# A change to a kernel

A Trainium2 kernel in Tile. Each change is traced through the code before it is run; then its result is given, and at the end why.

## The inputs

From the reference program:

~~~python
D_MODEL = 1024
BATCH = 1
SEQ = 2048
DEPTH = 1
DEC_BATCH = 8
DEC_SEQ = 8
PAST_LEN = 16384
PAGE_SIZE = 128
MIX_WIDTH = D_MODEL
HGRN_WIDTH = MIX_WIDTH // 2
CONV_WIDTH = MIX_WIDTH - HGRN_WIDTH
HGRN_HEAD_DIM = 128
HGRN_HEADS = HGRN_WIDTH // HGRN_HEAD_DIM
CONV_K = 3
D_FF = 4 * D_MODEL
CHUNK = 64
PROJ_WIDTH = 4 * HGRN_WIDTH + 3 * CONV_WIDTH
SPLITS = (HGRN_WIDTH, 2 * HGRN_WIDTH, 3 * HGRN_WIDTH, 4 * HGRN_WIDTH,
          4 * HGRN_WIDTH + CONV_WIDTH, 4 * HGRN_WIDTH + 2 * CONV_WIDTH)
ALPHA = float((2 * DEPTH) ** 0.25)
BETA = float((8 * DEPTH) ** -0.25)
LN_EPS = 1e-5
RMS_EPS = 1e-6
kernel_name = "hgrn2_shortconv_hybrid_step"
_first_inputs = setup_inputs
_narrow_inputs = setup_inputs
~~~

The reference program's inputs, by name, type and shape:

~~~text
x_prompt: float32 [1, 2048, 1024]
x_sample: float32 [8, 8, 1024]
state_hgrn: float32 [1, 8, 4, 128, 128]
state_conv: float32 [1, 8, 2, 512]
w_in: float32 [1, 1024, 3584]
lb_logits: float32 [1, 512]
conv_w: float32 [1, 3, 512]
onorm_g: float32 [1, 512]
w_out: float32 [1, 1024, 1024]
ln1_g: float32 [1, 1024]
ln1_b: float32 [1, 1024]
w_ff1: float32 [1, 1024, 4096]
w_ff2: float32 [1, 4096, 1024]
ln2_g: float32 [1, 1024]
ln2_b: float32 [1, 1024]
~~~

## The kernel

This version passes the check below.

~~~python
from contextlib import ExitStack
import numpy as np
import concourse.bass as bass
import concourse.tile as tile
from concourse import mybir
from concourse._compat import with_exitstack
F32 = mybir.dt.float32
F32R = mybir.dt.float32r
U8 = mybir.dt.uint8
AF = mybir.ActivationFunctionType
ALU = mybir.AluOpType
AX = mybir.AxisListType
P = 128
D = 1024
KT = D // P
SEQ = 2048
TB = 512
NB = SEQ // TB
NC = TB // P
NS = 64
SB = 1
NH = 4
NF = 32
FC = 4
ALPHA = float(2.0 ** 0.25)
LN_EPS = 1e-5
RMS_EPS = 1e-6
SLOT = TB + NS
NSLOT = 45
NCH = NF // FC
M_ORDER = (4, 5, 6, 7, 0, 1, 2, 3)
@with_exitstack
def hybrid_step(ctx, tc, a, o):
    nc = tc.nc
    v, s, g, te = nc.vector, nc.scalar, nc.gpsimd, nc.tensor
    cst = ctx.enter_context(tc.tile_pool(name="cst", bufs=1))
    pool = ctx.enter_context(tc.tile_pool(name="pool", bufs=1))
    psum = ctx.enter_context(tc.tile_pool(name="psum", bufs=8, space=bass.MemoryType.PSUM))
    count = [0]
    def new(shape, tag, bufs, dt=F32):
        count[0] += 1
        return pool.tile(list(shape), dt, tag=tag, bufs=bufs, name=f"{tag}{count[0]}")
    def S(shape=(P, SLOT), dt=F32):
        return new(shape, "S", NSLOT, dt)
    def TOK(dt=F32):
        return new((P, D), "tok", 8, dt)
    def SM(shape):
        return new(shape, "sm", 16)
    def SQ(shape):
        return new(shape, "sq", 10)
    def PS(shape=(P, 512)):
        count[0] += 1
        return psum.tile(list(shape), F32, tag="ps", bufs=8, name=f"ps{count[0]}")
    ident = cst.tile([P, P], F32, name="ident")
    masks = cst.tile([P, 5, NC * 64], U8, name="masks")
    smask = cst.tile([NS, 8], F32, name="smask")
    small = cst.tile([P, 36], F32, name="small")
    lnb = cst.tile([P, 4, D], F32, name="lnb")
    nhalf = cst.tile([P, NH], F32, name="nhalf")
    halo = cst.tile([P, 4, 2], F32, name="halo")
    lw = cst.tile([P, 6, NH], F32, name="lw")
    lbl, onorm, convw = small[:, 0:4], small[:, 4:8], small[:, 8:20]
    lngt, lnbt = small[:, 20:28], small[:, 28:36]
    lb, omlb = lw[:, 4, :], lw[:, 5, :]
    mask_f = S((P, 5, 64))
    def load_constants():
        nc.sync.dma_start(small, a["small"])
        nc.sync.dma_start(ident, a["ident"])
        nc.sync.dma_start(mask_f, a["masks"])
        nc.sync.dma_start(smask, a["smask"])
        g.memset(nhalf, -0.5)
        g.memset(halo, 0.0)
    def constants():
        v.tensor_reduce(lw[:, 0, :], lbl.unsqueeze(2), axis=AX.X, op=ALU.max)
        v.tensor_tensor(lw[:, 1, :], lbl, lw[:, 0, :], ALU.subtract)
        s.activation(lw[:, 2, :], lw[:, 1, :], AF.Exp)
        v.tensor_reduce(lw[:, 3, :], lw[:, 2, :].unsqueeze(2), axis=AX.X, op=ALU.add)
        v.reciprocal(lw[:, 0, :], lw[:, 3, :])
        v.tensor_tensor(lw[:, 1, :], lw[:, 2, :], lw[:, 0, :], ALU.mult)
        v.tensor_tensor(lb, lw[:, 1, :], lw[:, 1, :], ALU.subtract)
        v.tensor_scalar(omlb, lb, -1.0, 1.0, ALU.mult, ALU.add)
        v.tensor_copy(masks.rearrange("p l (c t) -> p l c t", c=NC),
                      mask_f.unsqueeze(2).to_broadcast([P, 5, NC, 64]))
    later = []
    def flush():
        while later:
            later.pop(0)()
    def split(hi, lo, src):
        s.activation(hi, src, AF.Copy)
        later.append(lambda: v.tensor_tensor(lo, src, hi.bitcast(F32), ALU.subtract))
    units, handles, stages = [], {}, {}
    at = {"dma": 0, "split": 0}
    def add_unit(src, scale=None, cols=D, use=None, spare=False):
        units.append((src, scale, cols, use, spare))
        return len(units) - 1
    def unit_dma():
        src, _, cols, _, _ = units[at["dma"]]
        st = TOK() if at["dma"] < 6 else new((P, D), "st", 3)
        nc.sync.dma_start(st[:, :cols], src)
        stages[at["dma"]] = st
        at["dma"] += 1
    def unit_split():
        i = at["split"]
        at["split"] += 1
        _, scale, _, use, spare = units[i]
        st = stages.pop(i)
        if use is not None:
            use(st)
            return
        wh = new((P, D), "wh", 4, F32R)
        if scale is None:
            s.activation(wh, st, AF.Copy)
        else:
            s.activation(wh, st, AF.Identity, scale=scale)
        def low():
            wl = TOK(F32R) if spare else new((P, D), "wl", 4, F32R)
            if scale is None:
                v.tensor_tensor(wl, st, wh.bitcast(F32), ALU.subtract)
            else:
                v.scalar_tensor_tensor(wl, st, scale, wh.bitcast(F32), ALU.mult, ALU.subtract)
            handles[i] = (wh, wl)
        later.append(low)
    def ahead(i):
        flush()
        while at["split"] < min(len(units), i):
            flush()
            if at["dma"] < min(len(units), at["split"] + 3):
                unit_dma()
            unit_split()
    def weights(i, kept=0):
        ahead(i + 4 - kept)
        return handles.pop(i)
    bg = []
    def pump():
        if bg:
            bg.pop(0)()
    def mm3(out, lh, ll, rh, rl, first, last):
        te.matmul(out, lh, rh, start=first, stop=False)
        te.matmul(out, lh, rl, start=False, stop=False)
        te.matmul(out, ll, rh, start=False, stop=last)
    def mm_pair(out, pair, rh, rl, first, last):
        te.matmul(out, pair, rh, start=first, stop=False)
        te.matmul(out, pair, rl, start=False, stop=last)
    def upper(bank):
        tmp = S((P, 512))
        s.activation(tmp[:NS], bank[NS:2 * NS, :], AF.Copy)
        return tmp[:NS]
    def ln_half(st, z, n, i):
        v.bn_stats(st[:n, 6 * i:6 * i + 6], z[:n, 512 * i:512 * i + 512])
    def ln_rstd(st, n):
        v.bn_aggr(st[:n, 12:14], st[:n, 0:12])
        v.tensor_scalar(st[:n, 14:15], st[:n, 13:14], LN_EPS, None, ALU.add)
        g.tensor_tensor(st[:n, 15:16], st[:n, 14:15], nhalf[:n, 0:1], ALU.pow)
    def ln_stats(z, n):
        st = SM((P, 17))
        for i in range(2):
            ln_half(st, z, n, i)
        ln_rstd(st, n)
        return st
    def layer_norm2(z, n, dst):
        st = [None]
        def a1():
            st[0] = ln_stats(z, n)
        def a2():
            v.scalar_tensor_tensor(z[:n], z[:n], st[0][:n, 12:13], lnb[:n, 2, :], ALU.subtract, ALU.mult)
        def a3():
            v.scalar_tensor_tensor(z[:n], z[:n], st[0][:n, 15:16], lnb[:n, 3, :], ALU.mult, ALU.add)
            nc.gpsimd.dma_start(dst, z[:n, :])
        return [a1, a2, a3]
    xt = [([], []) for _ in range(NB)]
    xpair = []
    plan = []
    def x_units(b):
        def use(st):
            for j in range(2):
                hi, lo = S((P, SLOT), F32R), S((P, SLOT), F32R)
                xt[b][0].append(hi)
                xt[b][1].append(lo)
                split(hi[:, 0:TB], lo[:, 0:TB], st[:, j * TB:(j + 1) * TB])
        def use_s(st):
            xpair.append(TOK(F32R))
            xp = xpair[0].rearrange("p (k t) -> p k t", t=P)
            split(xp[:, :, 0:NS], xp[:, :, NS:P], st[:, 0:KT * NS].rearrange("p (k t) -> p k t", t=NS))
            for k in range(KT):
                split(xt[b][0][k][:, TB:TB + NS], xt[b][1][k][:, TB:TB + NS], st[:, k * NS:(k + 1) * NS])
        return [(a["xt"][b, u], D, use) for u in range(4)] + ([(a["xst"], KT * NS, use_s)] if b == SB else [])
    def w_in(i):
        return add_unit(a["w_in"][i])
    for b in range(NB):
        pl = {}
        pl["m1"] = [w_in(0)]
        if b == 0:
            for src, cols, use in x_units(0):
                add_unit(src, cols=cols, use=use)
        pl["m1"] += [w_in(i) for i in (4, 1, 5, 2, 6, 3, 7)]
        pl["m2"] = [w_in(20 + i) for i in range(8)]
        pl["m3"] = [[w_in(8 + 3 * ct + j) for j in range(3)] for ct in range(4)]
        pl["tiles"] = [[0, 1], [2, 3, 4] if b == SB else [2, 3]]
        pl["m4"] = [[(m, add_unit(a["w_out"][m], scale=onorm[:, m:m + 1] if m < 4 else None)) for m in ms]
                    for ms in (M_ORDER, M_ORDER[:-2])]
        pl["nf"] = nf = 2 * FC + (2 if b == SB else 0)
        pl["f0"] = [[(f, add_unit(a["w_ff1"][f])) for f in range(n)] for n in (nf, nf - 2)]
        pl["ff"] = []
        nx = x_units(b + 1) if b + 1 < NB else []
        for c in range(NCH):
            row = []
            for k in range(4):
                u2 = add_unit(a["w_ff2"][c * 4 + k], spare=b == NB - 1 and c == NCH - 1 and k == 3)
                f = (c + 1) * FC + k
                u1 = add_unit(a["w_ff1"][f]) if nf <= f < NF else None
                if c >= NCH - 2 and nx:
                    src, cols, use = nx.pop(0)
                    add_unit(src, cols=cols, use=use)
                row.append((u2, u1))
            pl["ff"].append(row)
        for src, cols, use in nx:
            add_unit(src, cols=cols, use=use)
        plan.append(pl)
    for _ in range(6):
        unit_dma()
    load_constants()
    carry = None
    for b in range(NB):
        pl = plan[b]
        samp = b == SB
        ncols = TB + (NS if samp else 0)
        segs = [(0, 512)] if not samp else [(0, 256), (256, 320)]
        nt = NC + (1 if samp else 0)
        tsz = [P] * NC + ([NS] if samp else [])
        tcol = [c * P for c in range(nt)]
        if b == 0:
            while at["split"] < 7:
                if at["split"] >= 6:
                    unit_dma()
                unit_split()
                flush()
            constants()
        xh, xl = xt[b]
        qs, ks, fs, scs, kds = {}, {}, {}, {}, {}
        tot7 = SM((P, NH, NC))
        tot3 = SM((P, NH, 8)) if samp else None
        sscs, skds = {}, {}
        vg = {}
        gates, ready = [], []
        cath, catl = {}, {}
        def ptile(u):
            wh, wl = weights(u)
            banks = [PS() for _ in segs]
            for k in range(KT):
                for (c0, n), ps in zip(segs, banks):
                    mm3(ps[:, :n], wh[:, k * P:(k + 1) * P], wl[:, k * P:(k + 1) * P],
                        xh[k][:, c0:c0 + n], xl[k][:, c0:c0 + n], k == 0, k == KT - 1)
                if k == 3:
                    yield
            return banks
        def m1():
            for i in range(8):
                h, isf = i // 2, i % 2
                banks = yield from ptile(pl["m1"][i])
                if not isf:
                    q, sg = S(), S()
                    for (c0, n), ps in zip(segs, banks):
                        s.activation(sg[:, c0:c0 + n], ps[:, :n], AF.Sigmoid)
                    def silu(h=h, q=q, sg=sg, banks=banks):
                        for (c0, n), ps in zip(segs, banks):
                            v.tensor_tensor(q[:, c0:c0 + n], ps[:, :n], sg[:, c0:c0 + n], ALU.mult)
                        qs[h] = q
                    later.append(silu)
                else:
                    sp, sn = S(), S()
                    for (c0, n), ps in zip(segs, banks):
                        s.activation(sp[:, c0:c0 + n], ps[:, :n], AF.Sigmoid)
                        s.activation(sn[:, c0:c0 + n], ps[:, :n], AF.Sigmoid, scale=-1.0)
                    s.activation(sp[:, :ncols], sp[:, :ncols], AF.Identity, scale=omlb[:, h:h + 1],
                                 bias=lb[:, h:h + 1])
                    s.activation(sn[:, :ncols], sn[:, :ncols], AF.Copy, scale=omlb[:, h:h + 1])
                    fs[h], ks[h] = sp, sn
                    later.append(lambda h=h: ready.append(h))
                if b == 0 and i >= 4:
                    nc.sync.dma_start(lnb[:, i - 4, :], a["lnb"][:, i - 4, :])
                yield
        def m2():
            for part in range(2):
                banks = [PS() for _ in range(nt)]
                for u in range(4):
                    wh, wl = weights(pl["m2"][part * 4 + u])
                    for j in range(2):
                        k = 2 * u + j
                        for t in range(nt):
                            n = tsz[t]
                            cs = slice(tcol[t], tcol[t] + n)
                            rh, rl = wh[:, j * 512:(j + 1) * 512], wl[:, j * 512:(j + 1) * 512]
                            if t == NC:
                                mm_pair(banks[t], xpair[0][:, k * P:(k + 1) * P], rh, rl, k == 0, k == KT - 1)
                            else:
                                mm3(banks[t], xh[k][:, cs], xl[k][:, cs], rh, rl, k == 0, k == KT - 1)
                        yield
                for t in range(nt):
                    n = tsz[t]
                    if part == 0:
                        vg[t] = TOK()
                    z = vg[t][:n, part * 512:part * 512 + 512]
                    if t == NC:
                        up = upper(banks[t])
                        def gate_s(z=z, up=up, ps=banks[t], part=part):
                            if part == 0:
                                v.tensor_tensor(z, ps[:NS, :], up, ALU.add)
                                return
                            v.tensor_tensor(up, ps[:NS, :], up, ALU.add)
                            s.activation(z, up, AF.Sigmoid)
                            v.tensor_tensor(z, up, z, ALU.mult)
                            gates.append(True)
                        later.append(gate_s)
                    elif part == 0:
                        s.activation(vg[t][:n, 0:512], banks[t][:n, :], AF.Copy)
                    else:
                        s.activation(vg[t][:n, 512:1024], banks[t][:n, :], AF.Sigmoid)
                        def gate(z=vg[t][:n, 512:1024], ps=banks[t][:n, :]):
                            v.tensor_tensor(z, ps, z, ALU.mult)
                            gates.append(True)
                        later.append(gate)
            xpair.clear()
        ych, ycl = [], []
        ycp = S((P, 4, P), F32R) if samp else None
        def m3():
            for ct in range(4):
                w0, w1, w2 = (convw[:, ct * 3 + j:ct * 3 + j + 1] for j in range(3))
                banks = yield from ptile(pl["m3"][ct][0])
                cc = S()
                for (c0, n), ps in zip(segs, banks):
                    s.activation(cc[:, c0:c0 + n], ps[:, :n], AF.Copy)
                yield
                banks = yield from ptile(pl["m3"][ct][1])
                u = S()
                us = None
                v.tensor_copy(u[:, 0:2], halo[:, ct, :])
                for (c0, n), ps in zip(segs, banks):
                    m = min(n, TB - c0)
                    v.tensor_tensor(u[:, 2 + c0:2 + c0 + m], ps[:, :m], cc[:, c0:c0 + m], ALU.mult)
                    if m < n:
                        us = SQ((P, 8, 10))
                        nc.gpsimd.dma_start(us[:, :, 0:2], a["cbuf"][ct])
                        v.tensor_tensor(us[:, :, 2:10], ps[:, m:n].rearrange("p (b t) -> p b t", t=8),
                                        cc[:, TB:TB + NS].rearrange("p (b t) -> p b t", t=8), ALU.mult)
                v.tensor_copy(halo[:, ct, :], u[:, TB:TB + 2])
                t = S()
                s.activation(t[:, 0:TB], u[:, 0:TB], AF.Copy, scale=w0)
                def taps(t=t, u=u, us=us, w0=w0, w1=w1, w2=w2, ct=ct):
                    v.scalar_tensor_tensor(t[:, 0:TB], u[:, 1:1 + TB], w1, t[:, 0:TB], ALU.mult, ALU.add)
                    v.scalar_tensor_tensor(t[:, 0:TB], u[:, 2:2 + TB], w2, t[:, 0:TB], ALU.mult, ALU.add)
                    if samp:
                        ts_ = t[:, TB:TB + NS].rearrange("p (b t) -> p b t", t=8)
                        v.tensor_scalar(ts_, us[:, :, 0:8], w0, None, ALU.mult)
                        v.scalar_tensor_tensor(ts_, us[:, :, 1:9], w1, ts_, ALU.mult, ALU.add)
                        v.scalar_tensor_tensor(ts_, us[:, :, 2:10], w2, ts_, ALU.mult, ALU.add)
                        nc.gpsimd.dma_start(o["cs"][ct], us[:, :, 8:10])
                later.append(taps)
                yield
                banks = yield from ptile(pl["m3"][ct][2])
                for (c0, n), ps in zip(segs, banks):
                    v.tensor_tensor(t[:, c0:c0 + n], ps[:, :n], t[:, c0:c0 + n], ALU.mult)
                hi, lo = S((P, SLOT), F32R), S((P, SLOT), F32R)
                split(hi[:, :TB], lo[:, :TB], t[:, :TB])
                if samp:
                    split(ycp[:, ct, 0:NS], ycp[:, ct, NS:P], t[:, TB:ncols])
                ych.append(hi)
                ycl.append(lo)
                yield
            if b == NB - 1:
                nc.gpsimd.dma_start(o["cp"], halo)
        def head(h):
            q, k, f = qs[h], ks[h], fs[h]
            q3 = q[:, :TB].rearrange("p (c t) -> p c t", t=P)
            k3 = k[:, :TB].rearrange("p (c t) -> p c t", t=P)
            sc = S((P, NC, P))
            scs[h] = sc
            sch = sc.rearrange("p c t -> p (c t)")
            if samp:
                ssc = SQ((P, NS))
                sscs[h] = ssc
            tt = S()
            cur, off, end = f, 0, 0
            for lev in range(-1, 7):
                ps = PS((P, NC, P))
                L = 1 << max(lev, 0)
                for c in range(NC):
                    for x, y, w in (((0, 0, P),), ((0, 32, 32), (64, 96, 32)), ((0, 64, 64),))[max(lev - 4, 0)]:
                        te.matmul(ps[x:x + w, c, y:y + w], k3[:, c, x:x + w], q3[:, c, y:y + w], start=True, stop=True)
                if samp and lev < 3:
                    ps2 = PS()
                    te.matmul(ps2[:NS, :NS], k[:, TB:TB + NS], q[:, TB:TB + NS], start=True, stop=True)
                if lev < 0:
                    v.tensor_tensor(sc, ps, ident.unsqueeze(1).to_broadcast([P, NC, P]), ALU.mult)
                    if samp:
                        v.tensor_tensor(ssc[:NS, :], ps2[:NS, :NS], ident[:NS, :NS], ALU.mult)
                    v.tensor_tensor(q[:, :ncols], q[:, :ncols], f[:, :ncols], ALU.mult)
                    yield
                    continue
                if lev > 4:
                    for x in range(0, P, 2 * L):
                        v.tensor_copy(sc[x:x + L, :, x + L:x + 2 * L], ps[x:x + L, :, x + L:x + 2 * L])
                else:
                    v.copy_predicated(
                        sch.rearrange("p (j r l) -> p j r l", r=2, l=L)[:, :, 1, :],
                        masks[:, lev, :].rearrange("p (j l) -> p j l", l=L),
                        ps.rearrange("p c t -> p (c t)").rearrange("p (j r l) -> p j r l", r=2, l=L)[:, :, 1, :],
                    )
                if samp and lev < 3:
                    v.copy_predicated(
                        ssc[:NS, :].rearrange("p (j r l) -> p j r l", r=2, l=L)[:, :, 1, :],
                        masks[:NS, lev, 0:NS // 2].rearrange("p (j l) -> p j l", l=L),
                        ps2[:NS, :NS].rearrange("p (j r l) -> p j r l", r=2, l=L)[:, :, 1, :],
                    )
                cols = ncols if lev < 3 else TB
                n2 = cols // (2 * L)
                tv = cur[:, off:off + 2 * n2].rearrange("p (j r) -> p j r", r=2)
                qv = q[:, :cols].rearrange("p (j r l) -> p j r l", r=2, l=L)
                kv = k[:, :cols].rearrange("p (j r l) -> p j r l", r=2, l=L)
                v.tensor_tensor(qv[:, :, 1, :], qv[:, :, 1, :], tv[:, :, 0:1].to_broadcast([P, n2, L]), ALU.mult)
                v.tensor_tensor(kv[:, :, 0, :], kv[:, :, 0, :], tv[:, :, 1:2].to_broadcast([P, n2, L]), ALU.mult)
                if lev == 6:
                    v.tensor_tensor(tot7[:, h, :], tv[:, :, 0], tv[:, :, 1], ALU.mult)
                else:
                    noff = end
                    end = noff + n2
                    v.tensor_tensor(tt[:, noff:noff + n2], tv[:, :, 0], tv[:, :, 1], ALU.mult)
                    cur, off = tt, noff
                    if samp and lev == 2:
                        v.tensor_copy(tot3[:, h, :], tt[:, noff + TB // 8:noff + TB // 8 + 8])
                yield
            ps = PS((P, NC, P))
            for c in range(NC):
                te.transpose(ps[:, c, :], k3[:, c, :], ident)
            kd = S((P, NC, P))
            s.activation(kd, ps, AF.Copy)
            kds[h] = kd
            if samp:
                ps2 = PS()
                te.transpose(ps2[:NS, :P], k[:, TB:TB + NS], ident)
                skd = SQ((P, P))
                s.activation(skd[:NS, :], ps2[:NS, :P], AF.Copy)
                skds[h] = skd
            yield
        def out_stages(c, pso, n):
            ms = SM((P, 12))
            og = S((P, NH, P))
            for h in range(NH):
                s.activation(og[:n, h, :], pso[:n, h, :], AF.Square, scale=float(P ** -0.5),
                             accum_out=ms[:n, h:h + 1])
            yield
            v.tensor_scalar(ms[:n, 4:8], ms[:n, 0:4], RMS_EPS, None, ALU.add)
            g.tensor_tensor(ms[:n, 8:12], ms[:n, 4:8], nhalf[:n, :], ALU.pow)
            yield
            for h in range(NH):
                s.activation(og[:n, h, :], pso[:n, h, :], AF.Copy, scale=ms[:n, 8 + h:9 + h])
            yield
            v.tensor_tensor(og[:n], og[:n], vg.pop(c)[:n, 512:1024].rearrange("p (h d) -> p h d", d=P), ALU.mult)
            yield
            pst = PS((P, NH, P))
            for h in range(NH):
                te.transpose(pst[:, h, :n], og[:n, h, :], ident[:n, :n])
            if c == NC:
                cath[c] = hi = S((P, NH, P), F32R)
                split(hi[:, :, 0:NS], hi[:, :, NS:P], pst[:, :, :n])
            else:
                cath[c], catl[c] = S((P, NH, P), F32R), S((P, NH, P), F32R)
                split(cath[c], catl[c], pst)
            yield
        def chunks():
            nonlocal carry
            while len(kds) < NH or len(vg) < nt:
                yield
            sts = [carry]
            for c in range(NC):
                psu = PS((P, NH, P))
                for h in range(NH):
                    te.matmul(psu[:, h, :], kds[h][:, c, :], vg[c][:, h * P:(h + 1) * P], start=True, stop=True)
                st, old = S((P, NH, P)), sts[-1]
                if old is None:
                    v.tensor_copy(st, psu)
                else:
                    for h in range(NH):
                        v.scalar_tensor_tensor(st[:, h, :], old[:, h, :], tot7[:, h, c:c + 1], psu[:, h, :],
                                               ALU.mult, ALU.add)
                sts.append(st)
                yield
            kds.clear()
            carry = sts[NC]
            if b == NB - 1:
                nc.gpsimd.dma_start(o["hp"].rearrange("h k v -> k h v"), carry)
            while len(gates) < nt:
                yield
            live = []
            c = 0
            smp = sample() if samp else None
            while c < NC or live or smp:
                for gen in list(live):
                    if next(gen, 0) == 0:
                        live.remove(gen)
                if c < NC:
                    pso = PS((P, NH, P))
                    old = sts[c]
                    for h in range(NH):
                        te.matmul(pso[:, h, :], scs[h][:, c, :], vg[c][:, h * P:(h + 1) * P], start=True,
                                  stop=old is None)
                        if old is not None:
                            te.matmul(pso[:, h, :], qs[h][:, c * P:(c + 1) * P], old[:, h, :], start=False, stop=True)
                    sts[c] = None
                    gen = out_stages(c, pso, P)
                    next(gen)
                    live.append(gen)
                    c += 1
                elif smp:
                    r = next(smp, 0)
                    if r == 0:
                        smp = None
                    elif r is not None:
                        gen = out_stages(NC, r, NS)
                        next(gen)
                        live.append(gen)
                yield
        def sample():
            vs = vg[NC]
            pso = PS((P, NH, P))
            s0s = {}
            def load(h):
                s0s[h] = [S((P, 4, P)), S((P, 4, P))]
                for i in range(2):
                    nc.sync.dma_start(s0s[h][i], a["s0"][4 * i:4 * i + 4, h].rearrange("b k d -> k b d"))
            load(0)
            load(1)
            qmask = S((P, 8, NS))
            nc.sync.dma_start(qmask, a["qmask"])
            yield
            for h in range(NH):
                s0 = s0s.pop(h)
                vm = [S((P, 4, P)), S((P, 4, P))]
                for i in range(2):
                    v.tensor_tensor(vm[i][:NS], vs[:NS, h * P:(h + 1) * P].unsqueeze(1).to_broadcast([NS, 4, P]),
                                    smask[:, 4 * i:4 * i + 4].unsqueeze(2).to_broadcast([NS, 4, P]), ALU.mult)
                qm = S((P, 8, NS))
                v.tensor_tensor(qm, qs[h][:, TB:TB + NS].unsqueeze(1).to_broadcast([P, 8, NS]), qmask, ALU.mult)
                yield
                te.matmul(pso[:NS, h, :], sscs[h][:NS, :], vs[:NS, h * P:(h + 1) * P], start=True, stop=False)
                for bb in range(8):
                    te.matmul(pso[:NS, h, :], qm[:, bb, :], s0[bb // 4][:, bb % 4, :], start=False, stop=bb == 7)
                for i in range(2):
                    psu = PS((P, 4, P))
                    te.matmul(psu.rearrange("p b d -> p (b d)"), skds[h][:NS, :],
                              vm[i][:NS].rearrange("p b d -> p (b d)"), start=True, stop=True)
                    v.tensor_tensor(s0[i], s0[i], tot3[:, h, 4 * i:4 * i + 4].unsqueeze(2).to_broadcast([P, 4, P]),
                                    ALU.mult)
                    v.tensor_tensor(s0[i], s0[i], psu, ALU.add)
                    nc.gpsimd.dma_start(o["hs"][4 * i:4 * i + 4, h].rearrange("b k d -> k b d"), s0[i])
                if h + 2 < NH:
                    load(h + 2)
                yield
            yield pso
        def recur():
            live, nxt = [], 0
            while live or nxt < NH:
                if nxt < NH and nxt in ready:
                    live.append(head(nxt))
                    nxt += 1
                if len(live) < 2:
                    yield
                for gen in list(live):
                    if next(gen, 0) == 0:
                        live.remove(gen)
                    else:
                        yield
            yield from chunks()
        rec = recur()
        rec_done = False
        def rec_step():
            nonlocal rec_done
            if not rec_done:
                rec_done = next(rec, 0) == 0
        def main():
            yield from m1()
            yield from m2()
            yield from m3()
        for i, _ in enumerate(main()):
            rec_step()
            if i >= 16 and i % (2 if samp else 4) == 0:
                rec_step()
            pump()
        while bg:
            pump()
        xt[b] = None
        xh = xl = None
        x1 = {}
        x1h = [S((P, SLOT), F32R) for _ in range(KT)]
        x1l = [S((P, SLOT), F32R) for _ in range(KT)]
        def norm_steps(tl):
            steps = [([], []) for _ in range(8)]
            sts, tmps = {}, {}
            def stats(t):
                sts[t] = ln_stats(x1[t], tsz[t])
            def scale(t):
                st, n = sts[t], tsz[t]
                v.scalar_tensor_tensor(st[:n, 16:17], st[:n, 12:13], -1.0, st[:n, 15:16], ALU.mult, ALU.mult)
                s.activation(x1[t][:n, :], x1[t][:n, :], AF.Identity, scale=st[:n, 15:16], bias=st[:n, 16:17])
            def flip(t, i):
                n = tsz[t]
                ps = PS((P, 4, P))
                for j in range(4):
                    k = 4 * i + j
                    te.transpose(ps[:, j, :n], x1[t][:n, k * P:(k + 1) * P], ident[:n, :n])
                tmp = tmps[t, i] = S((P, 4, P))
                if i == 0:
                    for j in range(4):
                        k = 4 * i + j
                        s.activation(tmp[:, j, :n], ps[:, j, :n], AF.Identity, scale=lngt[:, k:k + 1],
                                     bias=lnbt[:, k:k + 1])
                else:
                    gt, bt = (x[:, 4 * i:4 * i + 4].unsqueeze(2).to_broadcast([P, 4, n]) for x in (lngt, lnbt))
                    v.tensor_tensor(tmp[:, :, :n], ps[:, :, :n], gt, ALU.mult)
                    v.tensor_tensor(tmp[:, :, :n], tmp[:, :, :n], bt, ALU.add)
            def part(t, i):
                tmp = tmps.pop((t, i))
                for j in range(4):
                    k = 4 * i + j
                    cs = slice(tcol[t], tcol[t] + tsz[t])
                    split(x1h[k][:, cs], x1l[k][:, cs], tmp[:, j, :tsz[t]])
            at_ = 2
            for i, t in enumerate(tl):
                steps[i][0].append(lambda t=t: stats(t))
                steps[i + 1][0].append(lambda t=t: scale(t))
                for k in range(2):
                    steps[at_][1].append(lambda t=t, k=k: flip(t, k))
                    steps[at_ + 1][0].append(lambda t=t, k=k: part(t, k))
                    at_ += 1 if tsz[t] == P else k
            return steps
        lnq = []
        def before():
            if lnq:
                for f in lnq[0][0]:
                    f()
        def after():
            if lnq:
                for f in lnq.pop(0)[1]:
                    f()
        def drain():
            while lnq:
                before()
                after()
        def affine(t, dh):
            z = x1[t][:tsz[t], dh * 512:dh * 512 + 512]
            for i, op in enumerate((ALU.mult, ALU.add)):
                v.tensor_tensor(z, z, lnb[:tsz[t], i, dh * 512:dh * 512 + 512], op)
        def add_sum(z, bank, t, scaled):
            up = upper(bank) if t == NC else None
            if scaled:
                v.scalar_tensor_tensor(z, z, ALPHA, bank[:tsz[t], :], ALU.mult, ALU.add)
            else:
                v.tensor_tensor(z, z, bank[:tsz[t], :], ALU.add)
            if up is not None:
                v.tensor_tensor(z, z, up, ALU.add)
        held = []
        def twice(passes, i):
            us = passes[i]
            if i == 1:
                yield held.pop()
                ahead(us[2][1] + 1)
                yield held.pop()
            for j, (x, u) in enumerate(us):
                w = weights(u, 1 if i == 0 and j == len(us) - 1 else 0)
                if i == 0 and j >= len(us) - 2:
                    held.append((x, w))
                yield x, w
        for ps_i, tl in enumerate(pl["tiles"]):
            for t in tl:
                n = tsz[t]
                x1[t] = TOK()
                src = a["x"][b * TB + t * P:b * TB + t * P + n, :] if t < NC else a["xs"]
                nc.sync.dma_start(x1[t][:n, :], src)
            banks = {(t, dh): PS() for t in tl for dh in range(2)}
            for i, (m, (wh, wl)) in enumerate(twice(pl["m4"], ps_i)):
                before()
                if m < 4:
                    while not all(t in cath for t in tl):
                        rec_step()
                    flush()
                for t in tl:
                    cs = slice(tcol[t], tcol[t] + P)
                    for dh in range(2):
                        ds_ = slice(dh * 512, dh * 512 + 512)
                        if t == NC:
                            mm_pair(banks[t, dh], cath[t][:, m, :] if m < 4 else ycp[:, m - 4, :],
                                    wh[:, ds_], wl[:, ds_], i == 0, i == 7)
                        else:
                            lh, ll = ((cath[t][:, m, :], catl[t][:, m, :]) if m < 4
                                      else (ych[m - 4][:, cs], ycl[m - 4][:, cs]))
                            mm3(banks[t, dh], lh, ll, wh[:, ds_], wl[:, ds_], i == 0, i == 7)
                rec_step()
                after()
            for t in tl:
                n = tsz[t]
                for dh in range(2):
                    ds_ = slice(dh * 512, dh * 512 + 512)
                    add_sum(x1[t][:n, ds_], banks[t, dh], t, True)
            drain()
            lnq += norm_steps(tl)
        cath, catl, ych, ycl = {}, {}, [], []
        hid, hidp = {}, {}
        def ff1(f, w, sg):
            wh, wl = w
            before()
            if f not in hid:
                hid[f] = (S((P, SLOT), F32R), S((P, SLOT), F32R))
            hi, lo = hid[f]
            banks = [PS() for _ in sg]
            for k in range(KT):
                for (c0, n), ps in zip(sg, banks):
                    mm3(ps[:, :n], wh[:, k * P:(k + 1) * P], wl[:, k * P:(k + 1) * P],
                        x1h[k][:, c0:c0 + n], x1l[k][:, c0:c0 + n], k == 0, k == KT - 1)
            r = S()
            for (c0, n), ps in zip(sg, banks):
                s.activation(r[:, c0:c0 + n], ps[:, :n], AF.Relu)
            a0, a1 = sg[0][0], sg[-1][0] + sg[-1][1]
            s.activation(r[:, a0:a1], r[:, a0:a1], AF.Square)
            split(hi[:, a0:min(a1, TB)], lo[:, a0:min(a1, TB)], r[:, a0:min(a1, TB)])
            if a1 > TB:
                if f // FC not in hidp:
                    hidp[f // FC] = S((P, FC, P), F32R)
                hp = hidp[f // FC][:, f % FC, :]
                split(hp[:, 0:NS], hp[:, NS:P], r[:, TB:a1])
            after()
        for f, w in twice(pl["f0"], 0):
            ff1(f, w, [(0, 256)])
        drain()
        flush()
        for t in range(nt):
            lnq += [([lambda t=t: affine(t, 0)], []), ([], [])]
        for f, w in twice(pl["f0"], 1):
            ff1(f, w, [(256, ncols - 256)])
        for t in range(nt):
            lnq += [([lambda t=t: affine(t, 1)], [])]
        def accumulate(c, t, dh, bank):
            add_sum(x1[t][:tsz[t], dh * 512:dh * 512 + 512], bank, t, c == 0)
        def ff2(bank, t, f, w, j, first, last):
            hi, lo = hid[f]
            cs = slice(tcol[t], tcol[t] + P)
            rh, rl = (x[:, j * 512:(j + 1) * 512] for x in w)
            if t == NC:
                mm_pair(bank, hidp[f // FC][:, f % FC, :], rh, rl, first, last)
            else:
                mm3(bank, hi[:, cs], lo[:, cs], rh, rl, first, last)
        def dst(t):
            return o["y"][b * TB + t * P:b * TB + t * P + tsz[t], :] if t < NC else o["ys"]
        for c in range(NCH):
            if b == NB - 1 and c == NCH - 1:
                ws = [weights(pl["ff"][c][i][0]) for i in range(4)]
                for t in range(nt):
                    n = tsz[t]
                    st = SM((P, 17))
                    for dh in range(2):
                        bank = PS()
                        for i in range(FC):
                            ff2(bank, t, c * FC + i, ws[dh * 2 + i // 2], i % 2, i == 0, i == FC - 1)
                        accumulate(c, t, dh, bank)
                        ln_half(st, x1[t], n, dh)
                    ln_rstd(st, n)
                    for dh in range(2):
                        ds_ = slice(dh * 512, dh * 512 + 512)
                        z = x1[t][:n, ds_]
                        v.scalar_tensor_tensor(z, z, st[:n, 12:13], lnb[:n, 2, ds_], ALU.subtract, ALU.mult)
                        v.scalar_tensor_tensor(z, z, st[:n, 15:16], lnb[:n, 3, ds_], ALU.mult, ALU.add)
                        nc.sync.dma_start(dst(t)[:, ds_], z)
                break
            for dh in range(2):
                banks = [PS() for _ in range(nt)]
                for u in range(2):
                    u2, u1 = pl["ff"][c][dh * 2 + u]
                    w = weights(u2)
                    for j in range(2):
                        for t in range(nt):
                            ff2(banks[t], t, c * FC + 2 * u + j, w, j, u == 0 and j == 0, u == 1 and j == 1)
                            if c == 0:
                                before()
                                after()
                    if u == 1:
                        for t in range(nt):
                            accumulate(c, t, dh, banks[t])
                    if u1 is not None:
                        ff1((c + 1) * FC + dh * 2 + u, weights(u1), segs)
            for f in range(c * FC, (c + 1) * FC):
                del hid[f]
            hidp.pop(c, None)
        for t in range(nt):
            bg.extend(layer_norm2(x1[t], tsz[t], dst(t)))
        x1 = x1h = x1l = None
def _masks():
    m = np.zeros((P, 5, 64), np.float32)
    for lev in range(5):
        L = 1 << lev
        for i in range(64):
            j = i // L
            m[2 * j * L:(2 * j + 1) * L, lev, i] = 1
    return m
def _layout(i):
    f = {k: np.asarray(x) for k, x in i.items()}
    x = f["x_prompt"][0]
    xs = f["x_sample"].reshape(NS, D)
    out = {}
    out["x"] = x
    out["xs"] = xs
    out["xt"] = x.reshape(NB, TB, 4, 2, P).transpose(0, 2, 4, 3, 1).reshape(NB, 4, P, 2 * TB)
    out["xst"] = xs.reshape(NS, KT, P).transpose(2, 1, 0).reshape(P, KT * NS)
    w = f["w_in"][0]
    def cols(lo, n):
        return w[:, lo:lo + n * P].reshape(KT, P, n, P).transpose(2, 1, 0, 3).reshape(n, P, D)
    q, fg = cols(0, 4), cols(512, 4)
    bb, cc, hh = cols(2048, 4), cols(2560, 4), cols(3072, 4)
    conv = np.stack([cc, hh, bb], 1).reshape(12, P, D)
    tok = w[:, 1024:2048].reshape(4, 2, P, 2, 512).transpose(3, 0, 2, 1, 4).reshape(8, P, D)
    out["w_in"] = np.concatenate([q, fg, conv, tok], 0)
    out["w_out"] = f["w_out"][0].reshape(8, P, D)
    out["w_ff1"] = f["w_ff1"][0].reshape(KT, P, NF, P).transpose(2, 1, 0, 3).reshape(NF, P, D)
    out["w_ff2"] = (f["w_ff2"][0].reshape(NF // FC, 2, 2, P, 2, 512).transpose(0, 4, 1, 3, 2, 5)
                    .reshape(NF // FC * 4, P, D))
    out["s0"] = f["state_hgrn"][0]
    out["cbuf"] = f["state_conv"][0].reshape(8, 2, 4, P).transpose(2, 3, 0, 1)
    out["small"] = np.concatenate([
        f["lb_logits"][0].reshape(4, P).T, f["onorm_g"][0].reshape(4, P).T,
        f["conv_w"][0].reshape(3, 4, P).transpose(2, 1, 0).reshape(P, 12),
        f["ln1_g"][0].reshape(KT, P).T, f["ln1_b"][0].reshape(KT, P).T], 1)
    ln = np.stack([f["ln1_g"][0], f["ln1_b"][0], f["ln2_g"][0], f["ln2_b"][0]], 0)
    out["lnb"] = np.broadcast_to(ln[None], (P, 4, D))
    out["ident"] = np.eye(P, dtype=np.float32)
    out["masks"] = _masks()
    sm = np.zeros((NS, 8), np.float32)
    for t in range(NS):
        sm[t, t // 8] = 1.0
    out["smask"] = sm
    out["qmask"] = np.broadcast_to(sm.T[None], (P, 8, NS))
    return {k: np.ascontiguousarray(x) for k, x in out.items()}
_OUTS = {"y": (SEQ, D), "ys": (NS, D), "hp": (NH, P, P), "cp": (P, 4, 2), "hs": (8, NH, P, P), "cs": (4, P, 8, 2)}
def kernel(**inputs):
    import concourse.bacc as _bacc
    from concourse.bass_utils import run_bass_kernel_spmd as _run
    arrays = _layout(inputs)
    nc = _bacc.Bacc("TRN2", target_bir_lowering=False, num_devices=1)
    a = {k: nc.dram_tensor(f"in_{k}", x.shape, mybir.dt.from_np(x.dtype), kind="ExternalInput").ap()
         for k, x in arrays.items()}
    o = {k: nc.dram_tensor(f"out_{k}", sh, F32, kind="ExternalOutput").ap() for k, sh in _OUTS.items()}
    with tile.TileContext(nc) as tc:
        with tc.manual_schedule():
            hybrid_step(tc, a, o)
    r = _run(nc, [{f"in_{k}": x for k, x in arrays.items()}], core_ids=[0])
    got = {k: np.asarray(r.results[0][f"out_{k}"]) for k in _OUTS}
    return (
        got["y"].reshape(1, SEQ, D),
        got["ys"].reshape(8, 8, D),
        got["hp"].reshape(1, 1, NH, P, P),
        np.ascontiguousarray(got["cp"].transpose(2, 1, 0)).reshape(1, 1, 2, 512),
        got["hs"].reshape(1, 8, NH, P, P),
        np.ascontiguousarray(got["cs"].transpose(2, 3, 0, 1)).reshape(1, 8, 2, 512),
    )
~~~

## The check

Each version is built for the chip and then run in the instruction-level simulator with its race detector on. The run must end, and the outputs must be finite and agree with the reference within bounds. A version can fail by a data race, a semaphore race, a deadlock, NaN or inf, wrong values, a read of memory that it has not written, or a refusal by the build. The simulator fills memory that was never written with NaN and refuses most reads of bytes that still belong to an earlier tile. Tile gives a tile its slot at its first write; tiles of one tag take their slots in the order in which the code first writes them, while other ready work may be reordered; a deadlock over slots is found when the kernel is built.

## Change 1, to the kernel above

~~~diff
--- before.py
+++ after.py
@@ -26,7 +26,10 @@
 LN_EPS = 1e-5
 RMS_EPS = 1e-6
 SLOT = TB + NS
-NSLOT = 45
+NSLOT = 29
+NFA = 8
+EV = lambda f, a0, a1: True
+AFF = lambda t, i: False
 NCH = NF // FC
 M_ORDER = (4, 5, 6, 7, 0, 1, 2, 3)
 @with_exitstack
@@ -44,6 +47,8 @@
         return new(shape, "S", NSLOT, dt)
     def TOK(dt=F32):
         return new((P, D), "tok", 8, dt)
+    def X():
+        return [[new((P, 4, SLOT), "X", 4, F32R) for _ in range(2)] for _ in range(2)]
     def SM(shape):
         return new(shape, "sm", 16)
     def SQ(shape):
@@ -167,23 +172,24 @@
             v.scalar_tensor_tensor(z[:n], z[:n], st[0][:n, 15:16], lnb[:n, 3, :], ALU.mult, ALU.add)
             nc.gpsimd.dma_start(dst, z[:n, :])
         return [a1, a2, a3]
-    xt = [([], []) for _ in range(NB)]
+    xt = {}
     xpair = []
     plan = []
     def x_units(b):
-        def use(st):
-            for j in range(2):
-                hi, lo = S((P, SLOT), F32R), S((P, SLOT), F32R)
-                xt[b][0].append(hi)
-                xt[b][1].append(lo)
-                split(hi[:, 0:TB], lo[:, 0:TB], st[:, j * TB:(j + 1) * TB])
+        def use(st, u):
+            if u == 0:
+                xt[b] = X()
+            hi, lo = (x[u // 2][:, 2 * (u % 2):2 * (u % 2) + 2, 0:TB] for x in xt[b])
+            split(hi, lo, st.rearrange("p (k t) -> p k t", t=TB))
         def use_s(st):
             xpair.append(TOK(F32R))
             xp = xpair[0].rearrange("p (k t) -> p k t", t=P)
-            split(xp[:, :, 0:NS], xp[:, :, NS:P], st[:, 0:KT * NS].rearrange("p (k t) -> p k t", t=NS))
-            for k in range(KT):
-                split(xt[b][0][k][:, TB:TB + NS], xt[b][1][k][:, TB:TB + NS], st[:, k * NS:(k + 1) * NS])
-        return [(a["xt"][b, u], D, use) for u in range(4)] + ([(a["xst"], KT * NS, use_s)] if b == SB else [])
+            src = st[:, 0:KT * NS].rearrange("p (k t) -> p k t", t=NS)
+            split(xp[:, :, 0:NS], xp[:, :, NS:P], src)
+            for i in range(2):
+                hi, lo = (x[i][:, :, TB:TB + NS] for x in xt[b])
+                split(hi, lo, src[:, 4 * i:4 * i + 4, :])
+        return [(a["xt"][b, u], D, lambda st, u=u: use(st, u)) for u in range(4)] + ([(a["xst"], KT * NS, use_s)] if b == SB else [])
     def w_in(i):
         return add_unit(a["w_in"][i])
     for b in range(NB):
@@ -198,7 +204,7 @@
         pl["tiles"] = [[0, 1], [2, 3, 4] if b == SB else [2, 3]]
         pl["m4"] = [[(m, add_unit(a["w_out"][m], scale=onorm[:, m:m + 1] if m < 4 else None)) for m in ms]
                     for ms in (M_ORDER, M_ORDER[:-2])]
-        pl["nf"] = nf = 2 * FC + (2 if b == SB else 0)
+        pl["nf"] = nf = NFA + (2 if b == SB else 0)
         pl["f0"] = [[(f, add_unit(a["w_ff1"][f])) for f in range(n)] for n in (nf, nf - 2)]
         pl["ff"] = []
         nx = x_units(b + 1) if b + 1 < NB else []
@@ -235,7 +241,7 @@
                 unit_split()
                 flush()
             constants()
-        xh, xl = xt[b]
+        xh, xl = ([x[k // 4][:, k % 4, :] for k in range(KT)] for x in xt[b])
         qs, ks, fs, scs, kds = {}, {}, {}, {}, {}
         tot7 = SM((P, NH, NC))
         tot3 = SM((P, NH, 8)) if samp else None
@@ -548,8 +554,9 @@
                     psu = PS((P, 4, P))
                     te.matmul(psu.rearrange("p b d -> p (b d)"), skds[h][:NS, :],
                               vm[i][:NS].rearrange("p b d -> p (b d)"), start=True, stop=True)
-                    v.tensor_tensor(s0[i], s0[i], tot3[:, h, 4 * i:4 * i + 4].unsqueeze(2).to_broadcast([P, 4, P]),
-                                    ALU.mult)
+                    for bb in range(4):
+                        s.activation(s0[i][:, bb, :], s0[i][:, bb, :], AF.Copy,
+                                     scale=tot3[:, h, 4 * i + bb:4 * i + bb + 1])
                     v.tensor_tensor(s0[i], s0[i], psu, ALU.add)
                     nc.gpsimd.dma_start(o["hs"][4 * i:4 * i + 4, h].rearrange("b k d -> k b d"), s0[i])
                 if h + 2 < NH:
@@ -582,16 +589,16 @@
             yield from m3()
         for i, _ in enumerate(main()):
             rec_step()
-            if i >= 16 and i % (2 if samp else 4) == 0:
+            if i >= 16 and i % (3 if samp else 4) == 0:
                 rec_step()
             pump()
         while bg:
             pump()
-        xt[b] = None
+        del xt[b]
         xh = xl = None
         x1 = {}
-        x1h = [S((P, SLOT), F32R) for _ in range(KT)]
-        x1l = [S((P, SLOT), F32R) for _ in range(KT)]
+        x1g = X()
+        x1h, x1l = ([x[k // 4][:, k % 4, :] for k in range(KT)] for x in x1g)
         def norm_steps(tl):
             steps = [([], []) for _ in range(8)]
             sts, tmps = {}, {}
@@ -608,21 +615,12 @@
                     k = 4 * i + j
                     te.transpose(ps[:, j, :n], x1[t][:n, k * P:(k + 1) * P], ident[:n, :n])
                 tmp = tmps[t, i] = S((P, 4, P))
-                if i == 0:
-                    for j in range(4):
-                        k = 4 * i + j
-                        s.activation(tmp[:, j, :n], ps[:, j, :n], AF.Identity, scale=lngt[:, k:k + 1],
-                                     bias=lnbt[:, k:k + 1])
-                else:
-                    gt, bt = (x[:, 4 * i:4 * i + 4].unsqueeze(2).to_broadcast([P, 4, n]) for x in (lngt, lnbt))
-                    v.tensor_tensor(tmp[:, :, :n], ps[:, :, :n], gt, ALU.mult)
-                    v.tensor_tensor(tmp[:, :, :n], tmp[:, :, :n], bt, ALU.add)
+                gt, bt = (x[:, 4 * i:4 * i + 4].unsqueeze(2).to_broadcast([P, 4, n]) for x in (lngt, lnbt))
+                v.tensor_tensor(tmp[:, :, :n], ps[:, :, :n], gt, ALU.mult)
+                v.tensor_tensor(tmp[:, :, :n], tmp[:, :, :n], bt, ALU.add)
             def part(t, i):
-                tmp = tmps.pop((t, i))
-                for j in range(4):
-                    k = 4 * i + j
-                    cs = slice(tcol[t], tcol[t] + tsz[t])
-                    split(x1h[k][:, cs], x1l[k][:, cs], tmp[:, j, :tsz[t]])
+                hi, lo = (x[i][:, :, tcol[t]:tcol[t] + tsz[t]] for x in x1g)
+                split(hi, lo, tmps.pop((t, i))[:, :, :tsz[t]])
             at_ = 2
             for i, t in enumerate(tl):
                 steps[i][0].append(lambda t=t: stats(t))
@@ -716,10 +714,13 @@
                     mm3(ps[:, :n], wh[:, k * P:(k + 1) * P], wl[:, k * P:(k + 1) * P],
                         x1h[k][:, c0:c0 + n], x1l[k][:, c0:c0 + n], k == 0, k == KT - 1)
             r = S()
+            a0, a1 = sg[0][0], sg[-1][0] + sg[-1][1]
             for (c0, n), ps in zip(sg, banks):
                 s.activation(r[:, c0:c0 + n], ps[:, :n], AF.Relu)
-            a0, a1 = sg[0][0], sg[-1][0] + sg[-1][1]
-            s.activation(r[:, a0:a1], r[:, a0:a1], AF.Square)
+            if EV(f, a0, a1):
+                s.activation(r[:, a0:a1], r[:, a0:a1], AF.Square)
+            else:
+                v.tensor_tensor(r[:, a0:a1], r[:, a0:a1], r[:, a0:a1], ALU.mult)
             split(hi[:, a0:min(a1, TB)], lo[:, a0:min(a1, TB)], r[:, a0:min(a1, TB)])
             if a1 > TB:
                 if f // FC not in hidp:
@@ -752,22 +753,32 @@
         for c in range(NCH):
             if b == NB - 1 and c == NCH - 1:
                 ws = [weights(pl["ff"][c][i][0]) for i in range(4)]
+                def finish(t, st):
+                    n = tsz[t]
+                    v.scalar_tensor_tensor(st[:n, 16:17], st[:n, 12:13], -1.0, st[:n, 15:16], ALU.mult, ALU.mult)
+                    for dh in (1, 0):
+                        ds_ = slice(dh * 512, dh * 512 + 512)
+                        z = x1[t][:n, ds_]
+                        if t == nt - 1 and dh == 1:
+                            v.scalar_tensor_tensor(z, z, st[:n, 12:13], lnb[:n, 2, ds_], ALU.subtract, ALU.mult)
+                            v.scalar_tensor_tensor(z, z, st[:n, 15:16], lnb[:n, 3, ds_], ALU.mult, ALU.add)
+                        else:
+                            s.activation(z, z, AF.Identity, scale=st[:n, 15:16], bias=st[:n, 16:17])
+                            v.tensor_tensor(z, z, lnb[:n, 2, ds_], ALU.mult)
+                            (v if t == nt - 1 else g).tensor_tensor(z, z, lnb[:n, 3, ds_], ALU.add)
+                        nc.sync.dma_start(dst(t)[:, ds_], z)
                 for t in range(nt):
-                    n = tsz[t]
                     st = SM((P, 17))
                     for dh in range(2):
                         bank = PS()
                         for i in range(FC):
                             ff2(bank, t, c * FC + i, ws[dh * 2 + i // 2], i % 2, i == 0, i == FC - 1)
                         accumulate(c, t, dh, bank)
-                        ln_half(st, x1[t], n, dh)
-                    ln_rstd(st, n)
-                    for dh in range(2):
-                        ds_ = slice(dh * 512, dh * 512 + 512)
-                        z = x1[t][:n, ds_]
-                        v.scalar_tensor_tensor(z, z, st[:n, 12:13], lnb[:n, 2, ds_], ALU.subtract, ALU.mult)
-                        v.scalar_tensor_tensor(z, z, st[:n, 15:16], lnb[:n, 3, ds_], ALU.mult, ALU.add)
-                        nc.sync.dma_start(dst(t)[:, ds_], z)
+                        ln_half(st, x1[t], tsz[t], dh)
+                        flush()
+                    ln_rstd(st, tsz[t])
+                    later.append(lambda t=t, st=st: finish(t, st))
+                flush()
                 break
             for dh in range(2):
                 banks = [PS() for _ in range(nt)]
@@ -790,7 +801,7 @@
             hidp.pop(c, None)
         for t in range(nt):
             bg.extend(layer_norm2(x1[t], tsz[t], dst(t)))
-        x1 = x1h = x1l = None
+        x1 = x1g = x1h = x1l = None
 def _masks():
     m = np.zeros((P, 5, 64), np.float32)
     for lev in range(5):
~~~

### Trace

**Step 1. The hunks, in order.**
- Constants: `NSLOT` 45 to 29; new `NFA`, `EV`, `AFF`.
- `X()`: four tiles `(P, 4, SLOT)` F32R, tag "X", `bufs` 4.
- `xt` becomes a dict; `x_units` writes slices of X tiles through 3-D splits; `use` takes `u`.
- `nf` uses `NFA`.
- `xh, xl` become lists of views.
- `sample`: the multiply by `tot3` becomes four ScalarE copies with a scale.
- The extra `rec_step` comes every 3 instead of every 2 when `samp`; `del xt[b]`; `x1g = X()`, with `x1h, x1l` as views.
- `flip` uses the VectorE form for both halves; `part` does one 3-D split.
- `ff1`: square chosen by `EV`.
- Final chunk: a deferred `finish`, with one add on GpSimd.
- End of block: `x1g` cleared.

**Step 2. Space.** An S slot is 576 * 4 = 2304 bytes per partition, and 16 fewer give 36,864. An X slot is 4 * 576 * 4 = 9216 bytes, and four take 36,864. The pool's growth is 0, so space closes.

**Step 3. Indices in `x_units`.** For u = 0: `x[0][:, 0:2, 0:TB]`; u = 1: `x[0][:, 2:4]`; u = 2: `x[1][:, 0:2]`; u = 3: `x[1][:, 2:4]`. Column group k is then tile `k // 4`, row `k % 4`, which matches `xh`. The source `(k t)` with t = 512 gives two groups, the same shape as the destination. `use_s` writes columns 512:576 of rows 0..3 of each tile from `src[:, 4*i:4*i+4]`. Values and coverage agree. `xt[b]` is made at u == 0, before the other units use it.

**Step 4. Who owns the X slots, first trips.** Four slots, four tiles per `X()`. Block 0: `xt[0]` takes all four. m1, m2 and m3 read them on TensorE. Then `x1g = X()` makes four more tiles, first written in `part`, after `main()` has been fully issued. That write waits for matmuls already issued, which need nothing later. The block 0 handover from `xt` to `x1g` closes.

**Step 5. The other handover: `x1g` of block b to `xt[b+1]`.** Question: is the first write of `xt[b+1]` placed after the last read of `x1g`? The readers are in `ff1`: `x1h[k][:, c0:c0 + n], x1l[k][:, c0:c0 + n]` for all eight k, so every `ff1` reads all four X tiles. The last call comes from `f = (c + 1) * FC + k` with `nf <= f < NF`: c = 6, k = 3, f = 31.

The x units are placed by `if c >= NCH - 2 and nx:`, which is c = 6 and 7. Let i be the index of c = 6's first `u2`. The unit list for b = 0 is then:
- i: w_ff2 24; i+1: w_ff1 28; i+2: x0
- i+3: w_ff2 25; i+4: w_ff1 29; i+5: x1
- i+6: w_ff2 26; i+7: w_ff1 30; i+8: x2
- i+9: w_ff2 27; i+10: w_ff1 31; i+11: x3

The x0 unit comes eight places before the weights of `ff1(31)`.

**Step 6. In issue order.** `weights(i)` calls `ahead(i + 4)`, so units up to i+3 are split, x0 included, if not already done. `use(st, 0)` calls `X()` and then `s.activation(hi, src, AF.Copy)`. That is the first write of an X tile, so it needs a slot. All four are held by `x1g`, whose tiles have reads by `ff1(28)` to `ff1(31)` still to come. The ScalarE activation therefore waits for TensorE's `ff1(31)`. The high part of that matmul's weights is `s.activation(wh, st, AF.Copy)` for unit i+10, which stands later in ScalarE's program. The Trainium skill states that ScalarE's queue is strict FIFO. In written order this is a cycle.

**Step 7. Can reordering break it?** Suppose the x0 split is held back while other ready work passes. Staging uses `new((P, D), "st", 3)` for every unit from 6 on: three slots, filled in unit order. x0, x1 and x2 each need a stage, at i+2, i+5 and i+8. Each stage is read by its split into X tiles:
- x0 and x1 are read into `xt[1][0][0]` and `xt[1][1][0]`;
- x2 is read into the tiles with index 1.

None of these reads can run before an X slot is freed, so all three stages stay occupied. Unit i+9 then has no "st" slot, and unit i+10 comes after it in the same tag. The weights of `ff1(31)` never arrive, `x1g` is never released, and the X slots are never freed. The cycle x0 split → X slot → `ff1(31)` → stage of i+10 → stages of x0..x2 → their splits stands under either ordering.

**Step 8. Could an X slot be freed earlier?** Freeing one tile would need all its readers done. k runs 0..7 in every `ff1`, covering `x[0]` and `x[1]` of both hi and lo, so none is free before f = 31. A fifth slot does not exist: `"X", 4`. In the old code each x unit took four small slots from 45 shared ones, independent of the release of `x1h` as a group; that freedom is gone.

**Step 9. Remaining places, briefly.**
- `sample`: ScalarE reads `s0` and a `[P,1]` scale from `tot3` in SBUF. All four bb are covered and the VectorE add follows through tracked dependencies. Legal.
- `flip`: one PSUM tensor input with a broadcast SBUF operand, the form previously used for i = 1. `part` reads the columns written. Closes.
- `EV` always returns True, so the square stays on ScalarE. `AFF` is unused. `NFA` = 8 equals `2 * FC`.
- `finish`: scale rstd and bias -mean * rstd give the same normalised value. The bias in `st[:n, 16:17]` is written before its reads, and `SM((P, 17))` has that column. The GpSimd add touches only SBUF tiles `x1` and `lnb`. `flush()` before `break` issues the last one.
- 29 S slots against the new demand: the 16 activation tiles have left this tag on both sides. An exact peak is not needed for the verdict; a shortage there would also show as a slot deadlock.

**Step 10. Weighing.** The arithmetic and operands hold. The fault is the X tag: one generation fills all its slots, while the next generation's first write is demanded before the last reads of the current one, and it holds the staging slots those reads need. It occurs on every schedule in block 0 at c = 6, and a slot deadlock is found during the build, before any values exist. The forecast is a deadlock.

Verdict before the run: it deadlocks (chance of passing: 4 in 100).

### Result

The version deadlocked.

~~~text
DeadlockException: Deadlock detected!
Tile X674_4162 (needed by I-4166, InstActivation from kernel.py::94) is waiting for a slot of tag 'X' of pool 'pool' (bufs=4); all of that tag's slots are held by X251_1607, X252_1608, X253_1609, X254_1610.
Tile st696_4272 (needed by I-4273, InstDMACopy from kernel.py::104) is waiting for a slot of tag 'st' of pool 'pool' (bufs=3); all of that tag's slots are held by st673_4160, st686_4204, st689_4234.
If the tiles on a line above must be live at the same time, raise bufs= for their tag or give some of them another tag.
  line 859, in kernel: with tile.TileContext(nc) as tc:
~~~

## Trying a fix

Steps 5 to 7 found it: X674 is the first tile of the next block's `xt`, X251_1607 to X254_1610 are `x1g`, and st673, st686 and st689 are the stages of x0, x1 and x2. The x units must be split after `ff1(31)`.

~~~diff
--- before.py
+++ after.py
@@ -215,5 +215,5 @@
                 f = (c + 1) * FC + k
                 u1 = add_unit(a["w_ff1"][f]) if nf <= f < NF else None
-                if c >= NCH - 2 and nx:
+                if c == NCH - 1 and k >= 2 and nx:
                     src, cols, use = nx.pop(0)
                     add_unit(src, cols=cols, use=use)
@@ -800,4 +800,6 @@
                 del hid[f]
             hidp.pop(c, None)
+            if c == NCH - 2:
+                x1g = x1h = x1l = None
         for t in range(nt):
             bg.extend(layer_norm2(x1[t], tsz[t], dst(t)))
~~~

If the weights of `ff1(31)` are unit p, x0 is now p+4. `weights(p)` splits only through p+3, so x0 follows the last X read. The names are dropped there too, and x0 still makes `xt` before the next block begins. No space is added. The main risk is hidden: 29 S slots may fall short in block 1, where the sample work now runs later. Success looks more likely than not. Chance of passing: 66 in 100.

The patched version passed the check.

The run confirms that the build orders and the outputs agree, with 29 S slots enough; it was not on a chip. The try's "st686 and st689" are the stages of w_ff2 25 and w_ff1 29, not x1 and x2. "must be split after" is too strong: it is enough that all work those matmuls wait for, the splits of their weights included, stands before the split of x0. The patch cures the handover and gives up earlier input staging. Clearing the names was not tested alone.

## Why change 1 failed

The deciding rule is that a slot is given at the tile's first write, while `tc.manual_schedule()` keeps ScalarE's instructions in written order. The first comes from the check's text, the second from the kernel's own line `with tc.manual_schedule():`. Where `tc.manual_schedule()` keeps that order, a blocked first write is fatal when the reads that would free its slot need weights split behind it on ScalarE. Before the change, input and `x1` operands drew small tiles from the 45 shared S slots.

On a chip. The build stops while the instructions are being ordered, so no program exists and nothing reaches a chip.

The trace in hindsight. Steps 5 and 6 decided it.

Step 6 is false in "reads by `ff1(28)` to `ff1(31)` still to come". The x0 split is issued inside the `weights` call of ff1(27), so ff1(27) to ff1(31) are outstanding, five calls.

Step 7 is false in "stands under either ordering". Its three stages held by x0, x1 and x2 and its stop at i+9 belong only to the supposed reordering. In the run the refused stage is that of x1, unit i+5, and the stages of x0, w_ff2 25 and w_ff1 29 hold the slots. The plain ScalarE-order cycle of step 6 accounts for the result.

Step 10 is false in "at c = 6" for the blocked write: the `weights` call of ff1(27) is the last one of c = 5. The new generation also holds one staging slot, that of x0, where step 10 speaks of several.

Step 9 left the peak of the 29 S slots uncounted. The failing run named no tile of that tag, and the patched version passed with 29, so no shortage was hidden behind the X handover.

To carry over. When a group of tiles fills its tag, find where the next group's first write is issued, look-ahead included, and check that every remaining read of the tile whose slot it takes can finish without work queued behind that write.
